# A change to a kernel

A Trainium2 kernel in raw Bass. Each change is traced through the code before it is run; then its result is given, and at the end why.

## The inputs

From the reference program:

~~~python
D_MODEL = 1024
BATCH = 1
SEQ = 256
DEPTH = 2
CHUNK = 64
QBLK = 128
EPS = 1e-6
A_HEADS = 8
A_HEAD_DIM = 64
A_WIDTH = A_HEADS * A_HEAD_DIM
A_DECAY_LORA = 64
A_AAA_LORA = 64
A_GATE_LORA = 128
A_GN_EPS = 64e-5
A_DECAY_SCALE = 0.6065306597126334
A_SHIFT_COLS = 3 * A_WIDTH + A_DECAY_LORA + A_AAA_LORA + A_GATE_LORA
A_SPLIT_POINTS = (A_WIDTH, 2 * A_WIDTH, 3 * A_WIDTH, 3 * A_WIDTH + A_DECAY_LORA,
                  3 * A_WIDTH + A_DECAY_LORA + A_AAA_LORA)
B_HEADS = 8
B_HEAD_DIM = 64
B_WIDTH = B_HEADS * B_HEAD_DIM
C_HEADS = 4
C_QK_DIM = 64
C_V_DIM = 2 * C_QK_DIM
C_QK_COLS = C_HEADS * 2 * C_QK_DIM
C_WIDTH = C_HEADS * C_V_DIM
ROPE_THETA = 500000.0
C_ROT_DIMS = C_QK_DIM // 4
N_BRANCHES = 3
D_FF = 2816
CONV_WIDTH = 3
GROUP_POINTS = (A_SHIFT_COLS,
                A_SHIFT_COLS + 3 * B_WIDTH,
                A_SHIFT_COLS + 3 * B_WIDTH + 2 * C_QK_COLS + C_WIDTH)
IN_COLS = GROUP_POINTS[2] + N_BRANCHES * D_MODEL
def setup_inputs(seed: int = 0) -> dict:
    key = jax.random.key(seed)
    ks = iter(jax.random.split(key, 40))
    nrm = lambda shape, scale: scale * jax.random.normal(next(ks), shape, jnp.float32)
    L, D = DEPTH, D_MODEL
    return {
        'x': nrm((BATCH, SEQ, D), 1.0),
        'norm_mix_g': 1.0 + nrm((L, D), 0.02),
        'norm_ffn_g': 1.0 + nrm((L, D), 0.02),
        'w_in': nrm((L, D, IN_COLS), D ** -0.5),
        'rwkv_mu': jax.random.uniform(next(ks), (L, A_SHIFT_COLS), jnp.float32),
        'rwkv_w0': nrm((L, A_WIDTH), 0.5),
        'rwkv_w_up': nrm((L, A_DECAY_LORA, A_WIDTH), 0.5 * A_DECAY_LORA ** -0.5),
        'rwkv_a0': nrm((L, A_WIDTH), 0.5),
        'rwkv_a_up': nrm((L, A_AAA_LORA, A_WIDTH), 0.5 * A_AAA_LORA ** -0.5),
        'rwkv_g_up': nrm((L, A_GATE_LORA, A_WIDTH), A_GATE_LORA ** -0.5),
        'rwkv_k_k': 0.85 + nrm((L, A_WIDTH), 0.05),
        'rwkv_k_a': 1.0 + nrm((L, A_WIDTH), 0.05),
        'rwkv_r_k': nrm((L, A_HEADS, A_HEAD_DIM), 0.1),
        'rwkv_ln_w': 1.0 + nrm((L, A_WIDTH), 0.02),
        'rwkv_ln_b': nrm((L, A_WIDTH), 0.02),
        'diff_lambda': nrm((L, 4, C_QK_DIM), 0.1),
        'diff_subln_g': 1.0 + nrm((L, C_V_DIM), 0.02),
        'w_branch_a': nrm((L, A_WIDTH, D), A_WIDTH ** -0.5),
        'w_branch_b': nrm((L, B_WIDTH, D), B_WIDTH ** -0.5),
        'w_branch_c': nrm((L, C_WIDTH, D), C_WIDTH ** -0.5),
        'w_out': nrm((L, D, D), D ** -0.5),
        'ffn_w_up': nrm((L, D, 2 * D_FF), D ** -0.5),
        'ffn_conv_w': nrm((L, CONV_WIDTH, 2 * D_FF), CONV_WIDTH ** -0.5),
        'ffn_conv_b': nrm((L, 2 * D_FF), 0.02),
        'ffn_w_down': nrm((L, D_FF, D), D_FF ** -0.5),
        'norm_final_g': 1.0 + nrm((D,), 0.02),
    }
def setup_inputs(seed=0):
    import zlib
    import numpy as np
    out = dict(_drawn_inputs(seed))
    spreads = {}
    factors = {'norm_ffn_g': 2.879,
     'rwkv_k_k': 8.0,
     'rwkv_ln_w': 7.148,
     'rwkv_ln_b': 6.401,
     'diff_lambda': 5.249,
     'diff_subln_g': 4.801,
     'ffn_conv_b': 2.954,
     'norm_final_g': 2.794}
    for name, (base, spread) in spreads.items():
        noise = np.random.default_rng([zlib.crc32(name.encode()), seed]).standard_normal(out[name].shape)
        drawn = base * np.exp(spread * noise) if base else spread * noise
        out[name] = __import__('jax').numpy.asarray(drawn.astype(out[name].dtype))
    for name, factor in factors.items():
        out[name] = (out[name] * factor).astype(out[name].dtype)
    return out
~~~

## The kernel

This version passes the check below. Parts that the changes do not touch are left out, as marked.

~~~python
from contextlib import ExitStack
import concourse.bass as bass
from concourse import mybir
F32 = mybir.dt.float32
F32R = mybir.dt.float32r
F16 = mybir.dt.float16
ALU = mybir.AluOpType
ACT = mybir.ActivationFunctionType
AX = mybir.AxisListType
P = 128
T = 256
D = 1024
KT = D // P
C = 128
HD = 64
AH = 8
CH = 4
BW = 512
BT = BW // P
FT = 2816 // P
SLAB = 1024
RING = 4
AHEAD = 3
DECAY_SCALE = 0.6065306597126334
A_SLABS = 14
LEVELS = (16, 32)
DENSE = ([("A", j) for j in range(6)]
# ... lines 28 to 35 left out
A_END = DENSE.index(("A", A_SLABS - 1)) + 1
SLABS = FFN0 + 3 * FT
FU = 4
FTURNS = (FT - 2) // FU
PLAIN_TURNS = 2
RATED_FROM = 2 + PLAIN_TURNS * FU
OUTS, OUT_OF = [], {}
# ... lines 43 to 52 left out
BANK = [0, 1, 2, 5] + [(m - 4) % 3 for m in range(4, len(OUTS) - KT)] + [5, 6, 7, 3] * 2
BEFORE = {m: max(p for p in range(m) if BANK[p] == BANK[m]) for m in range(len(OUTS)) if BANK[m] in BANK[:m]}
EMPTIED = {m: OUTS[:m + 1].count(OUTS[m]) for m in range(len(OUTS))}
WORK = [
# ... lines 57 to 67 left out
def placed(text):
    out, rest = [], list(WORK)
    for word in text.split():
        kind, _, span = word[0], word[0], word[1:]
        if kind == "+":
            for _ in range(int(span or 1)):
                out.append(rest.pop(0))
        else:
            first, _, last = span.partition("-")
            out += [(kind, n) for n in range(int(first), int(last or first) + 1)]
    return out + rest
STEPS = placed(
# ... lines 80 to 83 left out
ACT_STEPS = placed(
# ... lines 85 to 90 left out
DVE_STEPS = placed(
# ... lines 92 to 98 left out
TIMES = {}
ORD = {}
# ... lines 101 to 103 left out
X_STEP = {s: i for i, s in enumerate(s for s in STEPS if s[0] == "dxy" and s[2] < LEVELS[-1])}
X_STEPS = len(X_STEP)
CF = {"ident": (0, 128), "ones": (128, 128), "pad0": (256, 128), "cos": (384, 256), "sin": (640, 256),
      "rowL": (896, 128), "rowR": (1024, 64), "eps": (1088, 1), "gneps": (1089, 1), "kkb": (1090, 1), "kkm": (1098, 1), "kke": (1099, 1),
      "zero": (1091, 1), "quart": (1092, 4)}
NCF = 1100
BASE = 16
CB = {"maskS": (0, 128), "mask64": (128, 128), "skip": (256, 384), "eye64": (640, 64)}
CB.update({f"level{z}": (704 + 64 * i, 64) for i, z in enumerate(LEVELS)})
NCB = 704 + 64 * len(LEVELS)
# ... lines 114 to 118 left out
NPM = _o + _o % 2
UPS = PM["wa_up"][0]
X_PART = [slice(0, 2), slice(2, 4), slice(4, 8)]
HALF = [slice(0, SLAB // 2), slice(SLAB // 2, SLAB)]
NPF = 8 + 8 * FT
ACT_OWN = {"turn": 0, "layer": 16}
DVE_OWN = {"turn": 8, "layer": 124}
class Own:
    def __init__(self, eng, sem, counts):
        self.eng, self.sem, self.counts = eng, sem, counts
        self.base, self.n = 0, 0
    def mark(self, ins):
        ins.then_inc(self.sem, 1)
        self.n += 1
        return self.n
    def wait(self, n=None):
        self.eng.wait_ge(self.sem, self.base + (self.n if n is None else n))
def hybrid_blocks(nc, x_t, w_in, mix_in, ffn_in, fin_in, cf_in, cb_in, y_out):
    DEPTH = w_in.shape[0] // SLABS
    with ExitStack() as ctx:
        def sb(name, shape, dt=F32):
            return ctx.enter_context(nc.sbuf_tensor("sb_" + name, shape, dt))
        def sem(name):
            return ctx.enter_context(nc.semaphore(name))
        raw = sb("raw", [P, RING, SLAB])
        hi = sb("hi", [P, RING, SLAB], F32R)
        lo = sb("lo", [P, RING, SLAB], F32R)
# ... lines 146 to 149 left out
        oh, ol = o2[:, 0, :, :], o2[:, 1, :, :]
# ... lines 151 to 166 left out
        rs = sb("rs", [P, T + 2])
        def cst(name):
            a, n = CF[name]
            return cf[:, a:a + n]
        def unit(i, n=1):
            return rw[:, i * 1024:(i + n) * 1024]
        def tiles(i, n=1):
            return unit(i, n).rearrange("p (c t) -> p c t", t=T)
        R, K, V, KKt, A_, SG = [tiles(i) for i in (0, 1, 2, 4, 5, 6)]
        AR = unit(8, 2).rearrange("p (c h a t) -> p c h a t", c=BT, h=2, a=2)
        SQ, SB = tiles(8), tiles(9)
        PP = rw[:, 10240:10240 + 8 * (C + 1)].rearrange("p (n t) -> p n t", t=C + 1)
        DD, DG = rw[:, 10240:10496], rw[:, 10496:10752]
# ... lines 180 to 182 left out
        KV = unit(6).rearrange("p (q h c n) -> p q h c n", q=2, h=2, c=BT)
        NU = unit(5).rearrange("p (q c h n) -> p q c h n", q=4, c=2, h=2)
        OT = KKt
        GATE_UNIT = (1, 2, 5, 0, 3, 4)
        HF = unit(0, 2).rearrange("p (c t) -> p c t", t=T)
        XSQ = unit(2, 2).rearrange("p (c t) -> p c t", t=T)
        MG = unit(6, 2).rearrange("p (c t) -> p c t", t=T)
        BTMP = unit(8, 2).rearrange("p (b s c t) -> p b s c t", b=2, s=2, t=T)
        TMP = qb[:, 0:2, :]
        RATED = o2[:, :, BT:, :]
        XR = unit(4, 2).rearrange("p (k t) -> p k t", t=T)
        GF = unit(4)
        YT = unit(0, 2).rearrange("p (b n) -> p b n", b=4)
        UM = unit(8).rearrange("p (s t) -> p s t", s=4)
        CV = unit(9).rearrange("p (s t) -> p s t", s=4)
        ABT = inv[:, 0:2048].rearrange("p (c i n) -> p c i n", c=BT, i=4)
        KBT = inv[:, 2048:4096].rearrange("p (c i n) -> p c i n", c=BT, i=4)
        X = inv[:, 4096:5120].rearrange("p (c i n) -> p c i n", c=BT, i=4)
        Y = inv[:, 5120:6144].rearrange("p (c i n) -> p c i n", c=BT, i=4)
        M1 = unit(1).rearrange("p (c i n) -> p c i n", c=BT, i=4)
        BLK = [slice(HD * b, HD * (b + 1)) for b in range(2)]
        OTHER = BLK[::-1]
        HEAD_SUMS = ([(slice(0, P), slice(0, P), slice(0, 512), 0)]
                     + [(to, at, slice(512, 1024), 1) for to, at in zip(BLK, OTHER)])
        QUART = cst("quart")
        BIN, BTMP16 = inv[:, 6144:6400], inv[:, 4096:4224]
        BX, BA = inv[:, 5632:6144], inv[:, 5120:5632]
        BXT = BA
        BOUT = [unit(2)[:, a:a + 512].rearrange("p (n d k) -> p n d k", d=2, k=16) for a in (0, 512)]
        STAY = AB = [inv[:, a:a + 768].rearrange("p (h n) -> p h n", h=2) for a in (0, 4352)]
        LEFT = [inv[:, a:a + 768] for a in (768, 5120)]
        TAKE = [inv[:, 1536:2304], unit(10)[:, 0:768]]
        PARTNER = [tiles(8), tiles(9)]
        PC = inv[:, 2304:3328].rearrange("p (s m n) -> p s m n", s=2, m=2)
        ATC = inv[:, 3328:4352].rearrange("p (s k t) -> p s k t", s=2, k=2)
        OC = inv[:, 4352:5376].rearrange("p (c t) -> p c t", c=CH)
        OSQ = inv[:, 5376:6400].rearrange("p (c t) -> p c t", c=CH)
        psum = ctx.enter_context(nc.psum_tensor("psum", [P, 8, 512], F32))
        bank = [psum[:, i, :] for i in range(8)]
        def banks(b, n=2):
            return psum[:, b:b + n, :]
        def mask(name):
            a, n = CB[name]
            return cb[:, a:a + n]
        def par(name, i=0, n=1):
            a = PM[name][0]
            return pm[:, a + i:a + i + n]
        raw_in = [sem(f"raw_in{i}") for i in range(RING)]
        hi_done = sem("hi_done")
        lo_done = sem("lo_done")
        slab_done = sem("slab_done")
# ... lines 234 to 237 left out
        first_hi, first_lo = sem("first_half_hi"), sem("first_half_lo")
        down_done = sem("down_done")
        zeros_set, zeros_used = sem("zeros_set"), sem("zeros_used")
        ups_in_s = sem("low_rank_in")
        mix_in_s, ffn_in_s = sem("mix_params_in"), sem("ffn_params_in")
        square_done = sem("square_done")
        squared = sem("squared")
        rms_inv = sem("rms_inv")
        split_h, split_l = sem("split_h"), sem("split_l")
        merged_h, merged_l = sem("merged_h"), sem("merged_l")
        x_ready = sem("x_ready")
        mixed_now = sem("mixed_now")
        mixed = sem("mixed")
        partner_in = [sem("query_partners_in"), sem("key_partners_in")]
        gates_ready = sem("gates_ready")
        merged_b, merged = sem("merged_b"), sem("merged")
        y_ready, y_stored = sem("y_ready"), sem("y_stored")
        square_sum = sem("square_sum")
        up_scaled, low_out = sem("up_scaled"), sem("low_out")
        rated_x, rated_h, rated_l = sem("rated_x"), sem("rated_h"), sem("rated_l")
        tap2, conv_done = sem("tap2"), sem("conv_done")
        silu_done, prod_done, prod_h, prod_l = sem("silu_done"), sem("prod_done"), sem("prod_h"), sem("prod_l")
        pe_ = {k: sem("pe_" + k) for k in TIMES
               if k not in ("D", "E", "xs", "gsig", "prepa", "prepb", "rk", "kkn", "kkq", "lora", "gn3", "gn4", "rope",
                            "sel", "sol", "back", "place", "ov")}
        act_ = {k: sem("act_" + k) for k in TIMES
                if k not in ("D", "E", "xs", "norm", "prepa", "prepb", "bon", "mat", "m1", "dxy", "s", "as", "ov",
                             "rope", "gsig", "blk", "sol")}
        dve_ = {k: sem("dve_" + k) for k in TIMES
                if k not in ("D", "E", "xs", "norm", "lora", "up", "kkq", "kk", "natv", "natk", "u", "ov", "o", "gsig",
                             "ct", "cav", "blk")}
        dve_mid = {k: sem("dve_mid_" + k) for k in ("lam", "prepb", "bon", "cs", "crms", "place")}
        act_mid = {k: sem("act_mid_" + k) for k in ("up", "crms")}
        x_done = sem("x_done")
        diagonal_done = sem("first_half_of_inverse_done")
        ones_set = sem("ones_set")
        rates_decayed = sem("rates_decayed")
        act_own_s, dve_own_s = sem("act_own"), sem("dve_own")
        block = ctx.enter_context(nc.Block())
        def n_of(kind, l, k):
            return l * TIMES[kind] + k
        def n_out(l, m):
            return emptied[OUTS[m]], l * OUTS.count(OUTS[m]) + EMPTIED[m]
        OUT_BV, OUT_CV = OUT_OF[DENSE.index(("Bv", 3))][1], OUT_OF[DENSE.index(("Cv", 3))][1]
        OUT_BK, OUT_CQ, OUT_CK, OUT_O = (OUT_OF[DENSE.index(k)][0] for k in (("Bk", 3), ("Cq", 3), ("Ck", 3), ("O", 0)))
        def ahead_in(split, l, i, n):
            split(None, (n + AHEAD) % RING, l * SLABS + 3 * FU * i + n,
                  l * (16 * SLABS // RING) + (16 * 3 * FU // RING) * i + 16 * ((n + AHEAD) // RING + 1))
        def tap(col, k):
            return pf[:, bass.ds(col + k, 1)]
        def gate(g, c, n=1):
            i = GATE_UNIT[2 * g + c // BT]
            return tiles(i)[:, c % BT:c % BT + n, :]
        def on_diagonal(v):
            src = banks(4).rearrange("p h (k n) -> p (h k) n", n=HD)[:, :, BASE * v:BASE * (v + 1)]
            return BIN.rearrange("p (k q) -> p k q", k=16), src
        def nat(c, b):
            return BLK[b ^ (c & 1)]
        def nat_rows(q):
            return q // 2, q % 2
        def a_tile(j):
            if j < 2:
                return (DD, DG)[j][:, :]
            return (K, R, V)[(j - 2) // BT][:, (j - 2) % BT, :]
        @block.sync
        def _(sp):
            sp.dma_start(raw[:, 0, HALF[0]], w_in[0, :, HALF[0]]).then_inc(first_in, 16)
            sp.dma_start(pm[:, 0:UPS], mix_in[0, :, 0:UPS]).then_inc(mix_in_s, 16)
            sp.dma_start(raw[:, 0, HALF[1]], w_in[0, :, HALF[1]]).then_inc(raw_in[0], 16)
            sp.dma_start(x[:, X_PART[2], :], x_t[:, X_PART[2], :]).then_inc(x_in[2], 16)
            for s in (1, 2):
                sp.dma_start(raw[:, s], w_in[s]).then_inc(raw_in[s], 16)
            sp.dma_start(cf[:, :], cf_in).then_inc(const_in, 16)
            sp.dma_start(raw[:, 3], w_in[3]).then_inc(raw_in[3], 16)
            sp.dma_start(cb[:, :], cb_in).then_inc(const_in, 16)
            sp.dma_start(pm[:, UPS:], mix_in[0, :, UPS:]).then_inc(ups_in_s, 16)
            with sp.Fori(1, DEPTH * SLABS // RING + 1) as i:
                for s in range(RING):
                    sp.wait_ge(hi_done, RING * i + (s - RING + 1))
                    sp.wait_ge(lo_done, RING * i + (s - RING + 1))
                    sp.dma_start(raw[:, s], w_in[RING * i + s]).then_inc(raw_in[s], 16)
            for b in range(4):
                sp.wait_ge(y_ready, b + 1)
                sp.dma_start(y_out[b // 2, :, 512 * (b % 2):512 * (b % 2) + 512], YT[:, b, :]).then_inc(y_stored, 16)
            sp.wait_ge(y_stored, 64)
            sp.wait_ge(ups_in_s, 16 * DEPTH + 16)
            sp.wait_ge(mix_in_s, 16 * DEPTH + 16)
            sp.wait_ge(ffn_in_s, 16 * DEPTH + 16)
            for s in range(RING):
                sp.wait_ge(raw_in[s], 16 * (DEPTH * SLABS // RING + 1))
        @block.gpsimd
        def _(pool):
            pool.wait_ge(split_l, KT)
            pool.dma_start(pf[:, :], ffn_in[0]).then_inc(ffn_in_s, 16)
            for l in range(DEPTH):
                pool.wait_ge(act_["kk"], n_of("kk", l, 1))
                pool.memset(BX, 0.0).then_inc(ones_set, 1)
                pool.wait_ge(ones_set, 3 * l + 1)
                for a in range(2):
                    pool.memset(BX[:, BASE * a:BASE * a + 33 * (BASE - 1) + 1:33], 1.0).then_inc(ones_set, 1)
                pool.wait_ge(act_["o"], n_of("o", l, 1))
                for i in range(2):
                    pool.wait_ge(*n_out(l, (OUT_CQ, OUT_CK)[i]))
                    for m in range(2):
                        for b in range(2):
                            to, of = HD * m + 8 * b, HD * m + 8 * (1 - b)
                            pool.dma_start(PARTNER[i][to:to + 8], (qc, kc)[i][of:of + 8, :, :])\
                                .then_inc(partner_in[i], 16)
                if l == DEPTH - 1:
                    pool.wait_ge(rated_l, 2 * DEPTH)
                    pool.dma_start(GF[:, :], fin_in).then_inc(fin_loaded, 16)
                pool.wait_ge(conv_done, l * 2 * FT + 2 * FT)
                pool.dma_start(pf[:, :], ffn_in[l + 1]).then_inc(ffn_in_s, 16)
        @block.tensor
        def _(pe):
            def mm(out, lhsT, rhs, start, stop):
                return pe.matmul(out, lhsT, rhs, start=start, stop=stop, skip_group_check=True)
            def after(sig, kind, l, k):
                if k:
                    pe.wait_ge(sig[kind], n_of(kind, l, k))
            def split_mm(out, w, a, start, stop):
                mm(out, w[0], a[0], start, False)
                mm(out, w[0], a[1], False, False)
                return mm(out, w[1], a[0], False, stop)
            def dense(l, n):
                s, kind = n % RING, DENSE[n][0]
                pe.wait_ge(lo_done, l * SLABS + n + 1)
                for m in OUT_OF[n]:
                    if m in BEFORE and m not in OUT_OF[n - 1]:
# ... lines 367 to 386 left out
                else:
                    m = OUT_OF[n][0]
                    src = (oh, ol) if kind == "O" else (hh, hl)
                    for k in range(KT):
                        cols = slice(k * P, (k + 1) * P)
                        last = split_mm(bank[BANK[m]][:, 0:T], (hi[:, s, cols], lo[:, s, cols]),
                                        (src[0][:, k, :], src[1][:, k, :]), k == 0, k == KT - 1)
                last.then_inc(slab_done, 1)
            def two_slabs(slab, s0_, tiles):
                pe.wait_ge(lo_done, slab + 2)
                for k in range(KT):
                    pe.wait_ge(split_l, tiles + k + 1)
                    for i in range(2):
                        s, cols = (s0_ + i) % RING, slice(k * P, (k + 1) * P)
                        last = split_mm(bank[i][:, 0:T], (hi[:, s, cols], lo[:, s, cols]),
                                        (hh[:, k, :], hl[:, k, :]), k == 0, k == KT - 1)
                        if k == KT - 1:
                            last.then_inc(slab_done, 1)
            def two_of_output(l, n):
                for i in range(2):
                    pe.wait_ge(lo_done, l * SLABS + n + i + 1)
                    m = OUT_OF[n + i][0]
                    if m in BEFORE:
                        pe.wait_ge(*n_out(l, BEFORE[m]))
                for part in (range(0, 6), range(6, KT)):
                    for i in range(2):
# ... lines 413 to 419 left out
                        if part[-1] == KT - 1:
                            last.then_inc(slab_done, 1)
            def first_slab():
                pe.wait_ge(first_lo, 1)
                for k in range(KT):
                    if k == KT // 2:
                        pe.wait_ge(lo_done, 1)
                    pe.wait_ge(split_l, k + 1)
                    cols = slice(k * P, (k + 1) * P)
                    last = split_mm(bank[0][:, 0:T], (hi[:, 0, cols], lo[:, 0, cols]), (hh[:, k, :], hl[:, k, :]),
                                    k == 0, k == KT - 1)
                last.then_inc(slab_done, 1)
            def head_sums(b0, src):
                for b in range(2):
                    for rows, to in zip(BLK, OTHER if b else BLK):
                        last = mm(bank[b0 + b][to, :], cst("ones")[rows, 0:HD], src[rows, b * 512:(b + 1) * 512], True,
                                  True)
                return last
            def norm(n):
                pe.wait_ge(squared, n + 1)
                last = mm(bank[4][:, 0:T], cst("ones"), XSQ[:, 0, :], True, n % 2 == 1)
                if n % 2 == 0:
                    for tok in range(2):
                        last = mm(bank[4][:, T + tok:T + tok + 1], XSQ[:, 0, tok * P:(tok + 1) * P],
                                  cst("ones")[:, 0:1], False, True)
                last.then_inc(pe_["norm"], 1)
# ... lines 446 to 734 left out
            def ffn_up(l, t, n):
                if t == RATED_FROM:
                    pe.wait_ge(rated_l, 2 * l + 2)
                for which in range(2):
                    s, out = (n + which) % RING, bank[2 * (t % 2) + which]
                    pe.wait_ge(lo_done, l * SLABS + n + which + 1)
                    if t > 1:
                        pe.wait_ge(up_scaled, l * 2 * FT + 2 * t + which - 3)
                    tiles_k = [(k, slice(k * P, (k + 1) * P)) for k in range(KT)]
                    if t >= RATED_FROM:
                        for k, cols in tiles_k:
                            mm(out[:, :], hi[:, s, cols], RATED[:, :, k, :], k == 0, False)
                        for k, cols in tiles_k:
                            last = mm(out[:, 0:T], lo[:, s, cols], RATED[:, 0, k, :], False, k == KT - 1)
                    else:
                        for k, cols in tiles_k:
                            last = split_mm(out[:, 0:T], (hi[:, s, cols], lo[:, s, cols]), (hh[:, k, :], hl[:, k, :]),
                                            k == 0, k == KT - 1)
                    last.then_inc(slab_done, 1)
            def ffn_down(l, t, n):
                slab, s, last = l * SLABS + n, n % RING, t == FT - 1
                pe.wait_ge(lo_done, slab + 1)
                pe.wait_ge(prod_l, l * FT + t + 1)
                if l == DEPTH - 1:
                    if t == 0:
                        for tok in range(2):
                            for k in range(KT):
                                mm(bank[4 + 2 * tok + k // 4][:, k % 4 * P:(k % 4 + 1) * P],
                                   x[:, k, tok * P:(tok + 1) * P], cst("ident"), k % 4 == 0, False)
                    for b in range(4):
                        tok, cols = slice(b // 2 * P, (b // 2 + 1) * P), slice(b % 2 * 512, (b % 2 + 1) * 512)
                        out = split_mm(bank[4 + b][:, :], (oh[:, t % 4, tok], ol[:, t % 4, tok]),
                                       (hi[:, s, cols], lo[:, s, cols]), False, last)
                        if b == 3:
                            out.then_inc(slab_done, 1)
                        elif last:
                            out.then_inc(down_done, 1)
                    return
                for c in range(KT):
                    cols = slice(c * P, (c + 1) * P)
                    out = split_mm(bank[4 + c // 2][:, (c % 2) * T:(c % 2 + 1) * T], (hi[:, s, cols], lo[:, s, cols]),
                                   (oh[:, t % 4, :], ol[:, t % 4, :]), t == 0 and c % 2 == 0, False)
                    if c == KT - 1:
                        out.then_inc(slab_done, 1)
                    elif last and c % 2:
                        out.then_inc(down_done, 1)
            pe.wait_ge(zeros_set, 1)
            for n in range(5):
                last = mm(bank[7][:, 0:T], XSQ[:, 0, 0:P], XSQ[:, 0, :], n == 0, n == 4)
            last.then_inc(zeros_used, 1)
            for l in range(DEPTH):
                pe.wait_ge(mix_in_s, 16 * l + 16)
                for s in STEPS:
                    step(l, s)
                two_slabs(l * SLABS + FFN0, FFN0 % RING, l * 2 * KT + KT)
                norm(2 * l + 1)
                ffn_up(l, 1, FFN0 + 2)
                for t in range(2, FT, 2):
                    n = FFN0 + 3 * t - 2
                    ffn_up(l, t, n)
                    ffn_up(l, t + 1, n + 2)
                    ffn_down(l, t - 2, n + 4)
                    ffn_down(l, t - 1, n + 5)
                ffn_down(l, FT - 2, SLABS - 2)
                ffn_down(l, FT - 1, SLABS - 1)
        @block.scalar
        def _(act):
            own = Own(act, act_own_s, ACT_OWN)
            def load_parameters(l):
                act.dma_start(pm[:, 0:UPS], mix_in[l, :, 0:UPS]).then_inc(mix_in_s, 16)
                act.dma_start(pm[:, UPS:], mix_in[l, :, UPS:]).then_inc(ups_in_s, 16)
            def do(out, in_, func, scale=1.0, bias=0.0, **kw):
                return act.activation(out, in_, func, scale=scale, bias=bias, **kw)
            def split(m, s, used, landed):
                act.wait_ge(raw_in[s], landed)
                if used is not None:
                    act.wait_ge(slab_done, used)
                do(hi[:, s, :], raw[:, s, :], ACT.Copy).then_inc(hi_done, 1)
            def ahead(l, n):
                split(n + AHEAD, (n + AHEAD) % RING, l * SLABS + n if n else None,
                      l * (16 * SLABS // RING) + 16 * ((n + AHEAD) // RING + 1))
            def hi_merged(l, cp):
                pair = slice(2 * cp, 2 * cp + 2)
                act.wait_ge(merged, l * (KT // 2) + cp + 1)
                do(oh[:, pair, :], MG[:, pair, :], ACT.Copy).then_inc(merged_h, 1)
            def empty(l, n):
                kind = DENSE[n][0]
# ... lines 822 to 828 left out
                elif kind in ("Bv", "Cv"):
                    act.wait_ge(slab_done, l * SLABS + n + 1)
                    for tt, m in enumerate(OUT_OF[n]):
                        do((vb if kind == "Bv" else vc)[:, tt, :], bank[BANK[m]][:, :], ACT.Copy,
                           scale=rs[:, T + tt:T + tt + 1]).then_inc(emptied["act"], 1)
                elif kind == "BR" and DENSE[n][1] == 2:
                    cp = DENSE[n][2]
# ... lines 836 to 839 left out
                elif kind == "O":
# ... lines 841 to 843 left out
                    act.wait_ge(*n_out(l, OUT_O + c))
                    do(hh[:, c, :], x[:, c, :], ACT.Copy, scale=pf[:, c:c + 1]).then_inc(split_h, 1)
                    if c % 2:
                        do(XSQ[:, c - 1:c + 1, :], x[:, c - 1:c + 1, :], ACT.Square).then_inc(square_done, 1)
            def square(b):
                do(XSQ[:, 2 * b:2 * b + 2, :], x[:, 2 * b:2 * b + 2, :], ACT.Square).then_inc(square_done, 1)
            def norm(n, b=4, w=T + 2):
                act.wait_ge(pe_["norm"], n + 1)
                own.mark(do(rs[:, 0:w], bank[b][:, 0:w], ACT.Ln, scale=1.0 / D, bias=cst("eps")))
                own.wait()
                do(rs[:, 0:w], rs[:, 0:w], ACT.Exp, scale=-0.5).then_inc(rms_inv, 1)
            def natural(to, src):
                to, src = [t.rearrange("p (k par n) -> p k par n", k=2, par=2) for t in (to, src)]
                do(to[:, :, 0, :], src[:, :, 0, :], ACT.Copy)
                for b, o in zip(BLK, OTHER):
                    ins = do(to[o, :, 1, :], src[b, :, 1, :], ACT.Copy)
                return ins
            def step(l, s):
# ... lines 862 to 868 left out
                elif kind == "xs":
                    if c == 0:
                        for b in range(4):
# ... lines 872 to 878 left out
                            for t in (2 * b, 2 * b + 1):
                                do(hh[:, t, :], x[:, t, :], ACT.Copy, scale=par("g", t)).then_inc(split_h, 1)
                            if l and b:
                                square(b - 1)
# ... lines 883 to 911 left out
                elif kind == "upg":
# ... lines 913 to 920 left out
                    own.wait()
                    do(PP, PP, ACT.Exp, scale=-DECAY_SCALE).then_inc(act_["upg"], 1)
                elif kind == "kkq":
                    act.wait_ge(mixed, l * A_SLABS + 6)
# ... lines 925 to 935 left out
                elif kind == "kkn":
                    own.wait()
                    own.mark(do(unit(9), unit(9), ACT.Ln, scale=float(2 ** 20), bias=cst("kke")))
                    own.wait()
                    do(unit(9), unit(9), ACT.Exp, scale=-0.5, bias=cst("kkb")).then_inc(act_["kkn"], 1)
                elif kind == "rk":
                    act.wait_ge(dve_mid["prepb"], n_of("prepb", l, 1))
# ... lines 943 to 950 left out
                elif kind == "sel":
                    act.wait_ge(pe_["blk"], n_of("blk", l, 1))
                    do(on_diagonal(0)[0], on_diagonal(0)[1], ACT.Copy, scale=QUART[:, 0:1]).then_inc(act_["sel"], 1)
                elif kind == "back":
                    act.wait_ge(dve_["sol"], n_of("sol", l, 5))
# ... lines 956 to 988 left out
                elif kind == "kv":
                    act.wait_ge(pe_["kv"], n_of("kv", l, 1))
                    do(KV.rearrange("p q h (k par) n -> p (q h) k par n", par=2)[:, :, :, 0, :],
                       bank[3].rearrange("p (a k n) -> p a k n", a=4, k=2), ACT.Copy).then_inc(act_["kv"], 1)
                elif kind == "u":
                    act.wait_ge(pe_["u"], n_of("u", l, c + 1))
# ... lines 995 to 1008 left out
                elif kind == "gn2":
# ... lines 1010 to 1013 left out
                    own.wait()
                    do(unit(6), unit(6), ACT.Exp, scale=-0.5).then_inc(act_["gn2"], 1)
                    act.preload_act_table_set("sigmoid_and_others")
                elif kind == "gn3":
# ... lines 1018 to 1021 left out
                elif kind == "gn4":
                    act.wait_ge(dve_["gn3"], n_of("gn3", l, 1))
                    do(oh[:, 0:BT, :], OT, ACT.Copy).then_inc(act_["gn4"], 1)
                elif kind == "bz":
                    act.wait_ge(pe_["bz"], n_of("bz", l, c + 1))
# ... lines 1027 to 1029 left out
                elif kind == "btri":
                    act.wait_ge(pe_["btri"], n_of("btri", l, c + 1))
                    do(AB[j][:, :, P:T], bank[4 + 2 * j][:, 0:T].rearrange("p (h n) -> p h n", h=2), ACT.Copy).then_inc(act_["btri"], 1)
                elif kind == "bav":
                    act.wait_ge(pe_["bav"], n_of("bav", l, c + 1))
                    do(oh[:, BT + c, :], bank[7][:, 0:T], ACT.Copy).then_inc(act_["bav"], 1)
                elif kind == "cs":
                    n, keys = ORD[s], P * (s[2] + 1)
# ... lines 1038 to 1044 left out
                elif kind == "ct":
                    act.wait_ge(pe_["ct"], n_of("ct", l, c + 1))
                    do(ATC[:, c % 2, 0, :], bank[7][:, 0:T], ACT.Copy)
                    do(ATC[:, c % 2, 1, P:T], bank[7][:, T:T + P], ACT.Copy).then_inc(act_["ct"], 1)
                elif kind == "cav":
                    act.wait_ge(pe_["cav"], n_of("cav", l, c + 1))
                    do(OC[:, c, :], bank[7][:, 0:T], ACT.Copy)
                    do(OSQ[:, c, :], bank[7][:, 0:T], ACT.Square).then_inc(act_["cav"], 1)
                elif kind == "crms":
# ... lines 1054 to 1057 left out
                    own.wait()
                    do(OSQ[:, :, :], OSQ[:, :, :], ACT.Exp, scale=-0.5).then_inc(act_mid["crms"], 1)
                    act.wait_ge(dve_mid["crms"], n_of("crms", l, 1))
                    do(oh[:, 2 * BT:3 * BT, :], OC[:, :, :], ACT.Copy).then_inc(act_["crms"], 1)
                elif kind == "gsig":
                    act.wait_ge(*n_out(l, OUT_OF[DENSE.index(("G", KT * min(c, 2) + KT - 1))][0]))
# ... lines 1064 to 1072 left out
            def conv(l, t, u, which, col, reuse):
                act.wait_ge(up_scaled, l * 2 * FT + 2 * t + (which + 1))
                if reuse:
                    act.wait_ge(prod_l, l * FT + t + (-1))
                k = 2 * (u % 2) + which
                do(CV[:, k, :], UM[:, k, :], ACT.Identity, scale=tap(col, 2), bias=tap(col, 3)).then_inc(tap2, 1)
            def low_half(l, i, u, which):
                act.wait_ge(slab_done, l * SLABS + 3 * FU * i + (FFN0 + 3 * (u - u % 2) - 1 + 2 * (u % 2) + which))
                k = 2 * (u % 2) + which
                do(UM[:, k, :], bank[k][:, T:2 * T], ACT.Copy).then_inc(low_out, 1)
            def rated_hi(l, b):
                four = slice(4 * b, 4 * b + 4)
                act.wait_ge(rated_x, 2 * l + b + 1)
                do(RATED[:, 0, four, :], XR[:, four, :], ACT.Copy).then_inc(rated_h, 1)
            def silu(l, t, u):
                act.wait_ge(conv_done, l * 2 * FT + 2 * t + 1)
                g = CV[:, 2 * (u % 2), :]
                do(g, g, ACT.Silu).then_inc(silu_done, 1)
            def product(l, t, u):
                act.wait_ge(prod_done, l * FT + t + 1)
                do(oh[:, u % 4, :], CV[:, 2 * (u % 2), :], ACT.Copy).then_inc(prod_h, 1)
            def first_hi_of(half):
                act.wait_ge(raw_in[0] if half else first_in, 16)
                do(hi[:, 0, HALF[half]], raw[:, 0, HALF[half]], ACT.Copy).then_inc(hi_done if half else first_hi, 1)
                if half == 0:
                    act.wait_ge(mix_in_s, 16)
# ... lines 1099 to 1143 left out
                if l + 1 < DEPTH:
                    ahead(l, SLABS - 2)
                act.preload_act_table_set("natural_log_exp_and_others")
                assert own.n == ACT_OWN["layer"], ("act", own.n)
            own.base, own.n = DEPTH * ACT_OWN["layer"], 0
            for b in range(4):
                if b < 3:
                    act.wait_ge(down_done, 3 * DEPTH - 3 + b + 1)
                else:
                    act.wait_ge(slab_done, DEPTH * SLABS)
                do(XSQ[:, 2 * (b % 2):2 * (b % 2) + 2, :].rearrange("p c t -> p (c t)"), bank[4 + b][:, :], ACT.Square,
                   accum_out=rs[:, b:b + 1]).then_inc(square_done, 1)
                if b % 2:
                    r = rs[:, 4 + b // 2:5 + b // 2]
                    act.wait_ge(square_sum, b // 2 + 1)
                    own.mark(do(r, r, ACT.Ln, scale=1.0 / D, bias=cst("eps")))
                    own.wait()
                    do(r, r, ACT.Exp, scale=-0.5).then_inc(rms_inv, 1)
        @block.vector
        def _(dve):
            own = Own(dve, dve_own_s, DVE_OWN)
            tt = dve.tensor_tensor
            stt = dve.scalar_tensor_tensor
            def bc(ap, n, w):
                return ap.unsqueeze(2).broadcast_to([P, n, w])
            def rep(ap, n):
                return ap.unsqueeze(1).broadcast_to([P, n, ap.shape[1]])
            def rep_on(ap, n):
                return ap.unsqueeze(1).broadcast_to([ap.shape[0], n, ap.shape[1]])
            def quads(ap):
                return ap.rearrange("p (i n) -> p i n", i=4)
            def split(m, s, used, landed):
                if used is not None:
                    dve.wait_ge(slab_done, used)
                dve.wait_ge(hi_done, m + 1)
                tt(lo[:, s, :], raw[:, s, :], hi[:, s, :].bitcast(F32), ALU.subtract).then_inc(lo_done, 1)
            def ahead(l, n):
                split(l * SLABS + (n + AHEAD), (n + AHEAD) % RING, l * SLABS + n if n else None, None)
            def lo_x(l, half, t):
                dve.wait_ge(split_h, l * 2 * KT + KT * half + t + 1)
                stt(hl[:, t, :], x[:, t, :], pf[:, t:t + 1] if half else par("g", t),
                    hh[:, t, :].bitcast(F32), ALU.mult, ALU.subtract).then_inc(split_l, 1)
            def add_squares(n):
                dve.wait_ge(square_done, 4 * n + 4)
                own.mark(tt(XSQ[:, 0:4, :], XSQ[:, 0:4, :], XSQ[:, 4:8, :], ALU.add))
                own.wait()
                own.mark(tt(XSQ[:, 0:2, :], XSQ[:, 0:2, :], XSQ[:, 2:4, :], ALU.add))
                own.wait()
                tt(XSQ[:, 0, :], XSQ[:, 0, :], XSQ[:, 1, :], ALU.add).then_inc(squared, 1)
            def lo_merged(l, cp):
                pair = slice(2 * cp, 2 * cp + 2)
                dve.wait_ge(merged_h, l * (KT // 2) + cp + 1)
                tt(ol[:, pair, :], MG[:, pair, :], oh[:, pair, :].bitcast(F32), ALU.subtract).then_inc(merged_l, 1)
            def mix_before(l, j):
                dst = a_tile(j)
                dve.wait_ge(mixed_now, l * A_SLABS + j + 1)
                stt(dst[:, 1:T], TMP[:, j % 2, 0:T - 1], par("mu", j), dst[:, 1:T], ALU.mult, ALU.add)\
                    .then_inc(mixed, 1)
            def rotate(l, i):
                q = (qc, kc)[i]
                dve.wait_ge(partner_in[i], 64 * l + 64)
                own.mark(tt(PARTNER[i], PARTNER[i], rep(cst("sin"), BT), ALU.mult))
                own.mark(tt(q[:, :, :], q[:, :, :], rep(cst("cos"), BT), ALU.mult))
                own.wait()
                tt(q[:, :, :], q[:, :, :], PARTNER[i], ALU.add).then_inc(dve_["rope"], 1)
            def empty(l, n):
# ... lines 1210 to 1212 left out
                if kind not in ("Bv", "Cv"):
                    dve.wait_ge(slab_done, l * SLABS + n + 1)
                if kind == "A":
                    j = DENSE[n][1]
                    if j == 0:
                        dve.wait_ge(rms_inv, 2 * l + 1)
                    if j >= 2:
                        dve.wait_ge(mixed, l * A_SLABS + j - 1)
                    tt(TMP[:, j % 2, :], b[:, 0:T], rs[:, 0:T], ALU.mult).then_inc(emptied["dve"], 1)
                    if j:
                        mix_before(l, j - 1)
                elif kind in ("Bq", "Bk"):
                    if n == A_END:
                        dve.wait_ge(mixed, l * A_SLABS + A_SLABS)
                    stt((qb if kind == "Bq" else kb)[:, DENSE[n][1], :], b[:, 0:T],
                        HD ** -0.5 if kind == "Bq" else 1.0, rs[:, 0:T], ALU.mult, ALU.mult).then_inc(emptied["dve"], 1)
                elif kind in ("Cq", "Ck"):
                    tt((qc if kind == "Cq" else kc)[:, DENSE[n][1], :], b[:, 0:T], rs[:, 0:T], ALU.mult)\
                        .then_inc(emptied["dve"], 1)
                elif kind == "G":
                    g, c = divmod(DENSE[n][1], KT)
                    tt(gate(g, c)[:, 0, :], b[:, 0:T], rs[:, 0:T], ALU.mult).then_inc(emptied["dve"], 1)
                elif kind == "BR":
                    g, cp = DENSE[n][1:]
# ... lines 1237 to 1262 left out
            def step(l, s):
# ... lines 1264 to 1460 left out
                elif kind == "gn4":
                    dve.wait_ge(act_["gn4"], n_of("gn4", l, 1))
                    tt(ol[:, 0:BT, :], OT, oh[:, 0:BT, :].bitcast(F32), ALU.subtract).then_inc(dve_["gn4"], 1)
                elif kind == "bz":
                    dve.wait_ge(act_["bz"], n_of("bz", l, c + 1))
# ... lines 1466 to 1480 left out
                elif kind == "cs":
# ... lines 1482 to 1497 left out
                    own.wait()
                    stt(a, b, small[:, f + 8:f + 9], a, ALU.mult, ALU.add).then_inc(dve_["cs"], 1)
                elif kind == "rope":
                    rotate(l, c)
# ... lines 1502 to 1509 left out
            def scale_up(l, t, u, which, slab):
                k = 2 * (u % 2) + which
                dve.wait_ge(slab_done, slab + 1)
                tt(UM[:, k, :], bank[k][:, 0:T], rs[:, 0:T], ALU.mult).then_inc(up_scaled, 1)
            def add_up(l, t, u, which):
                k = 2 * (u % 2) + which
                dve.wait_ge(low_out, l * 2 * (FT - RATED_FROM) + 2 * t + (which + 1 - 2 * RATED_FROM))
                tt(UM[:, k, :], UM[:, k, :], bank[k][:, 0:T], ALU.add).then_inc(up_scaled, 1)
            def rate(k):
                ins = stt(XR[:, k, :], x[:, k, :], pf[:, k:k + 1], rs[:, 0:T], ALU.mult, ALU.mult)
                if k % 4 == 3:
                    ins.then_inc(rated_x, 1)
            def rated_lo(l, b):
                four = slice(4 * b, 4 * b + 4)
                dve.wait_ge(rated_h, 2 * l + b + 1)
                tt(RATED[:, 1, four, :], XR[:, four, :], RATED[:, 0, four, :].bitcast(F32), ALU.subtract)\
                    .then_inc(rated_l, 1)
            def conv(l, t, u, which, col):
                k = 2 * (u % 2) + which
                dve.wait_ge(tap2, l * 2 * FT + 2 * t + (which + 1))
                own.mark(stt(CV[:, k, 1:T], UM[:, k, 0:T - 1], tap(col, 1), CV[:, k, 1:T], ALU.mult, ALU.add))
                own.wait()
                stt(CV[:, k, 2:T], UM[:, k, 0:T - 2], tap(col, 0), CV[:, k, 2:T], ALU.mult, ALU.add)\
                    .then_inc(conv_done, 1)
            def product(l, t, u):
                g, v = CV[:, 2 * (u % 2), :], CV[:, 2 * (u % 2) + 1, :]
                dve.wait_ge(silu_done, l * FT + t + 1)
                dve.wait_ge(conv_done, l * 2 * FT + 2 * t + 2)
                tt(g, g, v, ALU.mult).then_inc(prod_done, 1)
            def product_lo(l, t, u):
                dve.wait_ge(prod_h, l * FT + t + 1)
                tt(ol[:, u % 4, :], CV[:, 2 * (u % 2), :], oh[:, u % 4, :].bitcast(F32), ALU.subtract)\
                    .then_inc(prod_l, 1)
            def first_lo_of(half):
                cols = HALF[half]
                dve.wait_ge(hi_done if half else first_hi, 1)
                tt(lo[:, 0, cols], raw[:, 0, cols], hi[:, 0, cols].bitcast(F32), ALU.subtract)\
                    .then_inc(lo_done if half else first_lo, 1)
            def add_down(l, b):
                if b < 3:
                    dve.wait_ge(down_done, 3 * l + b + 1)
                else:
                    dve.wait_ge(slab_done, l * SLABS + SLABS)
                pair = x[:, 2 * b:2 * b + 2, :].rearrange("p c t -> p (c t)")
                tt(pair, pair, bank[4 + b][:, :], ALU.add).then_inc(x_ready, 1)
            dve.memset(XSQ[:, 0, :], 0.0).then_inc(zeros_set, 1)
            for l in range(DEPTH):
# ... lines 1557 to 1562 left out
                ahead(l, FFN0 + 1)
                dve.wait_ge(rms_inv, 2 * l + 2)
                for t in range(2):
                    for which in range(2):
# ... lines 1567 to 1575 left out
                    def take(n):
                        ahead_in(lambda m, s, used, landed: split(used + AHEAD, s, used, None), l, i, n)
                    def up(t, u, which, slab):
                        if rated:
                            add_up(l, t, u, which)
                        else:
                            scale_up(l, t, u, which, slab)
# ... lines 1583 to 1603 left out
                def piece(i, u, r):
                    if i == 0:
                        first = 3 * (u // 2 - 1)
                        for k in ((first,), (first + 1, first + 2))[r]:
                            rate(k)
                    elif u == 2 and r == 0:
                        rated_lo(l, 0)
                    elif u == 2:
                        rate(6)
                        rate(7)
                    elif r == 1:
                        rated_lo(l, 1)
                turn(0, False)
                turn(1, False)
                with dve.Fori(PLAIN_TURNS, FTURNS) as i:
                    turn(i, True)
                assert own.n - before == DVE_OWN["turn"], ("dve turn", own.n - before)
                own.base, own.n = l * DVE_OWN["layer"], before + FTURNS * DVE_OWN["turn"]
                if l + 1 < DEPTH:
                    ahead(l, SLABS - 2)
                assert own.n == DVE_OWN["layer"], ("dve", own.n)
            own.base, own.n = DEPTH * DVE_OWN["layer"], 0
            dve.wait_ge(fin_loaded, 16)
            for i in range(2):
                dve.wait_ge(square_done, 8 * DEPTH + 2 * i + 2)
                tt(rs[:, 4 + i:5 + i], rs[:, 2 * i:2 * i + 1], rs[:, 2 * i + 1:2 * i + 2], ALU.add).then_inc(square_sum, 1)
                dve.wait_ge(rms_inv, 2 * DEPTH + i + 1)
                for b in (2 * i, 2 * i + 1):
                    stt(YT[:, b, :], bank[4 + b][:, :], rs[:, 4 + i:5 + i], GF[:, b % 2 * 512:(b % 2 + 1) * 512],
                        ALU.mult, ALU.mult).then_inc(y_ready, 1)
        return nc
def constants():
    import numpy as np
    cf, cb = np.zeros((P, NCF), np.float32), np.zeros((P, NCB), np.float32)
    def put(dst, where, name, a):
        dst[:a.shape[0], where[name][0]:where[name][0] + where[name][1]] = a
    i = np.arange(P)
    row, col = i[:, None], i[None, :]
    put(cf, CF, "ident", np.eye(P))
    put(cf, CF, "ones", np.ones((P, P)))
    half = HD // 8
    inv_freq = np.float32(500000.0) ** (-np.arange(0, 2 * half, 2, dtype=np.float32) / np.float32(2 * half))
    ang = inv_freq[:, None].astype(np.float32) * np.arange(T, dtype=np.float32)[None, :]
    cos, sin = np.ones((P, T)), np.zeros((P, T))
    for m in range(2):
        for o in (0, half):
            cos[m * HD + o:m * HD + o + half] = np.cos(ang)
            sin[m * HD + o:m * HD + o + half] = np.sin(ang) if o else -np.sin(ang)
    put(cf, CF, "cos", cos)
    put(cf, CF, "sin", sin)
    put(cf, CF, "rowL", np.broadcast_to((i < 64).astype(np.float32)[None, :], (P, P)))
    put(cf, CF, "rowR", np.full((P, 64), -1e30 / HD))
    for name, v in (("eps", 1e-6), ("gneps", 64e-5), ("kkb", 10 * np.log(2.0)), ("kkm", -1e-24),
                    ("kke", 2.0 ** 20 * 1e-24)):
        put(cf, CF, name, np.full((P, 1), v))
    put(cf, CF, "quart", row // BASE % 4 == np.arange(4)[None, :])
    put(cb, CB, "maskS", row < col)
    put(cb, CB, "mask64", np.concatenate([row % HD < col[:, 0:HD], row % HD <= col[:, 0:HD]], axis=1))
    put(cb, CB, "skip", np.concatenate([row <= col, np.zeros((P, P)), row <= col], axis=1))
    def level(t, s, z):
        return (t // (2 * z) == s // (2 * z)) & (t // z % 2 == 1) & (s // z % 2 == 0)
    row, col = row % HD, col[:, 0:HD]
    eye = (row == col).astype(np.float32)
    put(cb, CB, "eye64", eye)
    for z in LEVELS:
        put(cb, CB, f"level{z}", eye - level(row, col, z))
    return cf, cb.astype(np.float16)
def lay_out(a):
    import numpy as np
    L = a["w_in"].shape[0]
    f = {k: np.asarray(v) for k, v in a.items()}
    def cols_major(w, cols):
        n, k, m = w.shape
        return w.reshape(n, k // P, P, m // cols, cols).transpose(0, 3, 2, 1, 4)
# ... lines 1678 to 1680 left out
    def square(x):
        return cols_major(x, P).reshape(L, -1, P, SLAB)
    def values(x):
        return x.reshape(L, 4, 2, P, BW).transpose(0, 1, 3, 2, 4).reshape(L, 4, P, SLAB)
# ... lines 1685 to 1707 left out
    def vec(x):
        return x.reshape(L, -1, P).transpose(0, 2, 1)
# ... lines 1710 to 1729 left out
_INS = ["x_t", "w_stream", "mix_par", "ffn_par", "final_g", "const_f", "const_b"]
def kernel(**inputs):
# ... lines 1732 to 1736 left out
    args = [nc.dram_tensor(n, arrays[n].shape, mybir.dt.from_np(arrays[n].dtype), kind="ExternalInput").ap()
            for n in _INS]
    y = nc.dram_tensor("y_t", (2, P, D), F32, kind="ExternalOutput").ap()
# ... lines 1740 to 1744 left out
~~~

## The check

Each version is built for the chip and then run in the instruction-level simulator with its race detector on. The run must end, and the outputs must be finite and agree with the reference within bounds. A version can fail by a data race, a semaphore race, a deadlock, NaN or inf, wrong values, a read of memory that it has not written, or a refusal by the build. The simulator fills memory that was never written with NaN and refuses most reads of bytes that still belong to an earlier tile.

## Change 1, to the kernel above

~~~diff
--- before.py
+++ after.py
@@ -253,6 +253,7 @@
         merged_b, merged = sem("merged_b"), sem("merged")
         y_ready, y_stored = sem("y_ready"), sem("y_stored")
         square_sum = sem("square_sum")
+        y_weighted, y_last = sem("y_weighted"), sem("y_last")
         up_scaled, low_out = sem("up_scaled"), sem("low_out")
         rated_x, rated_h, rated_l = sem("rated_x"), sem("rated_h"), sem("rated_l")
         tap2, conv_done = sem("tap2"), sem("conv_done")
@@ -316,7 +317,7 @@
                     sp.wait_ge(hi_done, RING * i + (s - RING + 1))
                     sp.wait_ge(lo_done, RING * i + (s - RING + 1))
                     sp.dma_start(raw[:, s], w_in[RING * i + s]).then_inc(raw_in[s], 16)
-            for b in range(4):
+            for b in range(3):
                 sp.wait_ge(y_ready, b + 1)
                 sp.dma_start(y_out[b // 2, :, 512 * (b % 2):512 * (b % 2) + 512], YT[:, b, :]).then_inc(y_stored, 16)
             sp.wait_ge(y_stored, 64)
@@ -751,6 +752,22 @@
                             last = split_mm(out[:, 0:T], (hi[:, s, cols], lo[:, s, cols]), (hh[:, k, :], hl[:, k, :]),
                                             k == 0, k == KT - 1)
                     last.then_inc(slab_done, 1)
+            def last_down(l):
+                for tok in range(2):
+                    for t in (FT - 2, FT - 1):
+                        s = (SLABS - FT + t) % RING
+                        if tok == 0:
+                            pe.wait_ge(lo_done, l * SLABS + SLABS - FT + t + 1)
+                            pe.wait_ge(prod_l, l * FT + t + 1)
+                        of = slice(tok * P, (tok + 1) * P)
+                        for b in (2 * tok, 2 * tok + 1):
+                            cols = slice(b % 2 * 512, (b % 2 + 1) * 512)
+                            out = split_mm(bank[4 + b][:, :], (oh[:, t % 4, of], ol[:, t % 4, of]),
+                                           (hi[:, s, cols], lo[:, s, cols]), False, t == FT - 1)
+                            if b == 3:
+                                out.then_inc(slab_done, 1)
+                            elif t == FT - 1:
+                                out.then_inc(down_done, 1)
             def ffn_down(l, t, n):
                 slab, s, last = l * SLABS + n, n % RING, t == FT - 1
                 pe.wait_ge(lo_done, slab + 1)
@@ -767,8 +784,6 @@
                                        (hi[:, s, cols], lo[:, s, cols]), False, last)
                         if b == 3:
                             out.then_inc(slab_done, 1)
-                        elif last:
-                            out.then_inc(down_done, 1)
                     return
                 for c in range(KT):
                     cols = slice(c * P, (c + 1) * P)
@@ -795,8 +810,11 @@
                     ffn_up(l, t + 1, n + 2)
                     ffn_down(l, t - 2, n + 4)
                     ffn_down(l, t - 1, n + 5)
-                ffn_down(l, FT - 2, SLABS - 2)
-                ffn_down(l, FT - 1, SLABS - 1)
+                if l == DEPTH - 1:
+                    last_down(l)
+                else:
+                    ffn_down(l, FT - 2, SLABS - 2)
+                    ffn_down(l, FT - 1, SLABS - 1)
         @block.scalar
         def _(act):
             own = Own(act, act_own_s, ACT_OWN)
@@ -1159,6 +1177,11 @@
                     own.mark(do(r, r, ACT.Ln, scale=1.0 / D, bias=cst("eps")))
                     own.wait()
                     do(r, r, ACT.Exp, scale=-0.5).then_inc(rms_inv, 1)
+            act.wait_ge(rms_inv, 2 * DEPTH + 2)
+            act.wait_ge(y_weighted, 2)
+            do(YT[:, 3, :], YT[:, 3, :], ACT.Copy, scale=rs[:, 5:6]).then_inc(y_last, 1)
+            act.wait_ge(y_last, 1)
+            act.dma_start(y_out[1, :, 512:1024], YT[:, 3, :]).then_inc(y_stored, 16)
         @block.vector
         def _(dve):
             own = Own(dve, dve_own_s, DVE_OWN)
@@ -1625,11 +1648,20 @@
             own.base, own.n = DEPTH * DVE_OWN["layer"], 0
             dve.wait_ge(fin_loaded, 16)
             for i in range(2):
+                if i:
+                    for b in (2, 3):
+                        dve.wait_ge(*((down_done, 3 * DEPTH) if b == 2 else (slab_done, DEPTH * SLABS)))
+                        tt(YT[:, b, :], bank[4 + b][:, :], GF[:, (b - 2) * 512:(b - 1) * 512], ALU.mult)\
+                            .then_inc(y_weighted, 1)
                 dve.wait_ge(square_done, 8 * DEPTH + 2 * i + 2)
                 tt(rs[:, 4 + i:5 + i], rs[:, 2 * i:2 * i + 1], rs[:, 2 * i + 1:2 * i + 2], ALU.add).then_inc(square_sum, 1)
                 dve.wait_ge(rms_inv, 2 * DEPTH + i + 1)
-                for b in (2 * i, 2 * i + 1):
-                    stt(YT[:, b, :], bank[4 + b][:, :], rs[:, 4 + i:5 + i], GF[:, b % 2 * 512:(b % 2 + 1) * 512],
+                if i:
+                    dve.wait_ge(y_weighted, 1)
+                    dve.tensor_scalar(YT[:, 2, :], YT[:, 2, :], rs[:, 5:6], None, ALU.mult).then_inc(y_ready, 1)
+                    continue
+                for b in range(2):
+                    stt(YT[:, b, :], bank[4 + b][:, :], rs[:, 4:5], GF[:, b * 512:(b + 1) * 512],
                         ALU.mult, ALU.mult).then_inc(y_ready, 1)
         return nc
 def constants():
~~~

### Trace

1. The diff, hunk by hunk.
- Hunk 1 adds semaphores `y_weighted` and `y_last`.
- Hunk 2: the sync queue stores `YT[:, b, :]` for b = 0..2 only; `sp.wait_ge(y_stored, 64)` stays.
- Hunk 3 adds `last_down(l)`: the last two down slabs, ordered by token half, writing banks 4..7; ring slot `(SLABS - FT + t) % RING`; waits on `lo_done` and `prod_l`; increments `slab_done` and `down_done`.
- Hunk 4 drops the `down_done` increment from the last-layer branch of `ffn_down`.
- Hunk 5 calls `last_down` for `l == DEPTH - 1`.
- Hunk 6: ScalarE scales `YT[:, 3, :]` in place by `rs[:, 5:6]` and stores it.
- Hunk 7: VectorE multiplies banks 6 and 7 by `GF` into `YT[:, 2:4]` early, then scales `YT[:, 2]`.

2. Indices in `last_down`. FT = 2816/128 = 22, DEPTH = 2. For t = 20, `SLABS - FT + t` = SLABS − 2; for t = 21 it is SLABS − 1. These are the `n` values of the removed calls, so the slots and the `lo_done` targets (l·SLABS + n + 1) are unchanged. The `prod_l` targets are 43 and 44. `t % 4` is 0 and 1. Both waits fall in tok = 0 and therefore precede tok = 1.

3. Accumulation. Banks 4..7 are opened at t = 0 by the transposes with `start` at `k % 4 == 0`. Every matmul of `last_down` has `start=False`, so each bank still receives both t = 20 and t = 21. The sums are the same.

4. Increments in issue order:
- tok 0, t 20: banks 4, 5, none.
- tok 0, t 21: bank 4 `down_done` → 4; bank 5 → 5 (layer 0 left 3).
- tok 1, t 20: bank 6 none; bank 7 `slab_done` → 2·SLABS − 1.
- tok 1, t 21: bank 6 `down_done` → 6; bank 7 `slab_done` → 2·SLABS.

Totals match the earlier code. The branch removed in hunk 4 needed `last`, which no remaining last-layer call has (the loop ends at t − 1 = 19).

5. Does the later `slab_done` of slab SLABS − 2 close a cycle? It now comes after TensorE's waits `lo_done` ≥ 2·SLABS and `prod_l` ≥ 44. The split of slab SLABS − 1 waits for `used` = its index minus AHEAD, a slab three earlier. The call that waits for `slab_done` ≥ l·SLABS + SLABS − 2 is `ahead(l, SLABS - 2)`, skipped in the last layer. An `ahead` inside the last turn could at most wait on slabs completed before `last_down`. `turn` is partly left out, so its exact waits cannot be quoted. The printed lines show no cycle.

6. ScalarE's tail on PSUM. For b = 0..2 it waits `down_done` ≥ 4, 5, 6 and for b = 3 `slab_done` ≥ 2·SLABS, then reads `bank[4 + b]` with `ACT.Square` and increments `square_done` to 17, 18, 19, 20 (8 per layer gives 16 before). When `down_done` = 4, TensorE has finished bank 4 and writes only banks 5, 6, 7 afterwards. Against TensorE each read is ordered.

7. VectorE, i = 0. It waits `square_done` ≥ 18, so ScalarE's reads of banks 4 and 5 are complete, then `rms_inv` ≥ 5, then reads banks 4 and 5. TensorE is on banks 6 and 7 and ScalarE moves to bank 6. No bank is shared on this trip.

8. VectorE, i = 1, the new block. For b = 2: `dve.wait_ge(down_done, 3 * DEPTH)`, value 6, then `tt(YT[:, b, :], bank[4 + b][:, :], ...)` reads bank 6, all 128 partitions. ScalarE for b = 2 waits `3 * DEPTH - 3 + b + 1` = 6 on the same semaphore and reads `bank[6][:, :]`, all 128 partitions. For b = 3 both engines wait `slab_done` ≥ `DEPTH * SLABS` and both read bank 7.

9. Does anything order those two readers? In the passing code VectorE read banks 6 and 7 only after `dve.wait_ge(square_done, 8 * DEPTH + 2 * i + 2)` = 20, which follows both Squares. The new block stands before that wait. The latest ScalarE events VectorE has seen are `square_done` 18 and `rms_inv` 5, both earlier than the Square of bank 6. In the other direction, ScalarE's waits before that Square are `square_sum` ≥ 1, its own counter and `down_done`; `y_weighted` is waited on only after the loop. No semaphore links the pair on bank 6, and none on bank 7.

10. Is a read against a read a fault? The Trainium skill, "PSUM — Partial Sum Buffer", states that two different engines on one bank × quadrant at once raise `PSUM_COLLISION`, a ScalarE read with a VectorE read included, and that colliding readers mostly get wrong data. Both readers here are released by one TensorE increment, so on bank 7 they are likely to start together. This is an unordered PSUM bank conflict, present on every schedule as a missing edge.

11. Write of `YT[:, 2:4]`. These bytes are unit 1 of `rw`; ScalarE's Square outputs go to `XSQ`, units 2 and 3, and `GF` is unit 4, loaded under `fin_loaded`, waited on before the loop. The new writes follow `rms_inv` ≥ 5, the point at which the earlier code began writing `YT`. No overlap arises.

12. `tensor_scalar` on `YT[:, 2]`. It waits `y_weighted` ≥ 1, the first of two in-order VectorE increments, and `rms_inv` ≥ 6 for `rs[:, 5:6]`. `y_ready` reaches 3, matching the sync loop's last wait. Operands are fp32 SBUF from partition 0; each `tt` has one PSUM input, which is legal.

13. ScalarE's new tail. `rms_inv` ≥ 6 covers its own Exp on `rs[:, 5:6]`; `y_weighted` ≥ 2 covers VectorE's write of `YT[:, 3]`; `y_last` ≥ 1 precedes the DMA. The destination `y_out[1, :, 512:1024]` is the block b = 3 stored before.

14. `y_stored` receives 3 × 16 from the sync queue and 16 from ScalarE. The only wait is for the full 64, which needs all four transfers complete, so the two sources leave no ambiguity.

15. Deadlock in the tail? VectorE's new waits depend on TensorE and on VectorE's own earlier multiply (`y_weighted` ≥ 1) alone, and TensorE waits on nothing from the tail. ScalarE's `square_sum` ≥ 2 comes from VectorE after `square_done` ≥ 20, which ScalarE posts first. The chain ends.

16. Weighing. Indices, counts, values and SBUF ordering hold. The one fault found is in steps 8 to 10: VectorE and ScalarE read bank 6, then bank 7, with no order between them. The remaining doubt is whether the detector reports two reads of a bank; the check names PSUM bank conflicts among data races. The forecast is a data race, first on bank 6.

Verdict before the run: it fails with a data race (chance of passing: 22 in 100).

### Result

The version failed with a data race.

~~~text
PsumBankConflict: PSUM bank conflict (core 0): Activation READ(psum) and the earlier DVE READ(psum) both use PSUM bank 6, partitions 0-31, and nothing orders them: the earlier instruction is DVE instruction #1281 and engine Activation is only synchronized with DVE instructions through #1278.
Prior Instruction I-13586 : DVE TensorTensor wait:S[down_done]>=6 out=[dt.float32@sb_rw_set+1024:[[11272, 128], [1, 512]]] in=[dt.float32@psum_set+3072:[[4096, 128], [1, 512]], dt.float32@sb_rw_set+4096:[[11272, 128], [1, 512]]] op=AluOpType.mult  update:S[y_weighted]++1
Current Instruction I-10673 : ACT Activation wait:S[down_done]>=6 out=[dt.float32@sb_rw_set+2048:[[11272, 128], [1, 512]], dt.float32@sb_rs_set+2:[[258, 128], [1, 1]]] in=[dt.float32@psum_set+3072:[[4096, 128], [1, 512]], 0, 1, 0] func=ActivationFunctionType.Square  update:S[square_done]++1
~~~

## Trying a fix

Steps 8 to 10 found this fault: DVE TensorTensor, reading bank 6 after `down_done` ≥ 6, is unordered with the Activation Square released by the same count. Bank 7 has the same slip. Each multiply must follow its bank's Square through `square_done`, without waiting for `rms_inv`.

~~~diff
--- before.py
+++ after.py
@@ -1651,5 +1651,5 @@
                 if i:
                     for b in (2, 3):
-                        dve.wait_ge(*((down_done, 3 * DEPTH) if b == 2 else (slab_done, DEPTH * SLABS)))
+                        dve.wait_ge(square_done, 8 * DEPTH + b + 1)
                         tt(YT[:, b, :], bank[4 + b][:, :], GF[:, (b - 2) * 512:(b - 1) * 512], ALU.mult)\
                             .then_inc(y_weighted, 1)
~~~

The waits become 19 for bank 6 and 20 for bank 7, each posted by that bank's Square, which itself waited for TensorE. The multiply of bank 6 may run beside the Square of bank 7, on different banks. Neither Square waits on the new VectorE block, since `square_sum` ≥ 2 is waited on only after the Square of bank 7, so no cycle forms. The remaining risk is a hidden fault in the reordered `last_down` or the ScalarE store. Chance of passing: 88 in 100.

The patched version passed the check.

The pass confirms both orders in the simulator; the patched version was not run on a chip. The patch cures the fault, and `last_down`, the early multiplies and the ScalarE store stay. It gives up the overlap of each multiply with the Square of its own bank. Both multiplies still stand before the add that posts `square_sum`; the bank 7 multiply could follow that add, so that ScalarE's `Ln` need not wait behind it.

## Why change 1 failed

The rule comes from the Trainium skill, "PSUM — Partial Sum Buffer": two engines may not use one bank × quadrant at once, two reads included. On a chip an overlap raises `PSUM_COLLISION` and the readers mostly get wrong data, so the harm is real. Before the change, VectorE's wait for `square_done` ≥ `8 * DEPTH + 2 * i + 2`, after both Squares, protected its reads of the two banks.

The trace in hindsight. The forecast was right, and steps 8 to 10 decided it. Two side statements are false, and neither changes the forecast. Step 16 says that the check names PSUM bank conflicts among data races; the printed check lists a data race and does not mention them. Step 5 puts the slab waited for three earlier; `slab_done` ≥ N is reached when the slab of index N − 1 is done, so it is four earlier, the last user of the same ring slot. The result settles the doubt of step 16: the detector reports two reads of one bank. Step 5 rested on the left-out `turn`; the patched version keeps `last_down` and passed, so no cycle arises there in the simulator. The "8 per layer" of step 6 rested on the constant `8 * DEPTH`, since some Squares lie in left-out lines. The bank 7 conflict was not run alone, and the patched version removes it.

To carry over. When an access to a PSUM bank is moved or its waits are changed, list every other engine's access to the same bank and quadrant, reads included, and find the semaphore, or chain of semaphores, that orders each pair that could overlap. Two readers on different engines released by the same increment are unordered unless other semaphores link them.
